# A change to a kernel

A Trainium2 kernel in Tile. Each change is traced through the code before it is run; then its result is given, and at the end why.

## The inputs

From the reference program:

~~~python
D_MODEL = 1024
BATCH = 1
SEQ = 512
DEPTH = 1
CHUNK = 64
EPS = 1e-6
HG_HEADS = 8
HG_DK = 128
HG_DV = D_MODEL // HG_HEADS
HG_WIDTH_K = HG_HEADS * HG_DK
HG_WIDTH_V = HG_HEADS * HG_DV
GDN_QK_HEADS = 8
GDN_V_HEADS = 16
GDN_DK = 128
GDN_DV = 128
GDN_WIDTH_K = GDN_QK_HEADS * GDN_DK
GDN_WIDTH_V = GDN_V_HEADS * GDN_DV
CONV_K = 4
D_FF = 2816
IN_SIZES = (HG_WIDTH_K, HG_WIDTH_K, HG_WIDTH_V, HG_WIDTH_V,
            GDN_WIDTH_K, GDN_WIDTH_K, GDN_WIDTH_V, GDN_V_HEADS, GDN_V_HEADS, GDN_WIDTH_V,
            D_MODEL, D_MODEL)
IN_WIDTH = sum(IN_SIZES)
kernel_name = "hgrn2_gdn_gated_macaron_block"
_drawn_inputs = setup_inputs
def setup_inputs(seed: int = 0) -> dict:
    key = jax.random.key(seed)
    ks = jax.random.split(key, 20)
    f32 = jnp.float32
    L = DEPTH
    def dense(k, shape):
        return jax.random.normal(k, shape, f32) * shape[-2] ** -0.5
    def gain(k, shape):
        return 1.0 + 0.05 * jax.random.normal(k, shape, f32)
    A = jax.random.uniform(ks[8], (L, GDN_V_HEADS), f32, 1.0, 16.0)
    dt = jnp.exp(jax.random.uniform(ks[9], (L, GDN_V_HEADS), f32, math.log(1e-3), math.log(1e-1)))
    dt_bias = dt + jnp.log(-jnp.expm1(-dt))
    return {
        "x": jax.random.normal(ks[0], (BATCH, SEQ, D_MODEL), f32),
        "ffn1_norm": gain(ks[1], (L, D_MODEL)),
        "ffn1_w_in": dense(ks[2], (L, D_MODEL, 2 * D_FF)),
        "ffn1_w_out": dense(ks[3], (L, D_FF, D_MODEL)),
        "mix_norm": gain(ks[4], (L, D_MODEL)),
        "w_in": dense(ks[5], (L, D_MODEL, IN_WIDTH)),
        "hgrn_lb_logits": 0.5 * jax.random.normal(ks[6], (L + 1, HG_WIDTH_K), f32),
        "hgrn_out_norm": gain(ks[7], (L, HG_DV)),
        "gdn_conv_w": 0.5 * jax.random.normal(ks[10], (L, CONV_K, 2 * GDN_WIDTH_K + GDN_WIDTH_V), f32),
        "gdn_a_log": jnp.log(A),
        "gdn_dt_bias": dt_bias,
        "gdn_out_norm": gain(ks[11], (L, GDN_DV)),
        "w_branch_hgrn": dense(ks[12], (L, HG_WIDTH_V, D_MODEL)),
        "w_branch_gdn": dense(ks[13], (L, GDN_WIDTH_V, D_MODEL)),
        "w_out": dense(ks[14], (L, D_MODEL, D_MODEL)),
        "ffn2_norm": gain(ks[15], (L, D_MODEL)),
        "ffn2_w_in": dense(ks[16], (L, D_MODEL, 2 * D_FF)),
        "ffn2_w_out": dense(ks[17], (L, D_FF, D_MODEL)),
        "final_norm": gain(ks[18], (D_MODEL,)),
    }
def setup_inputs(seed=0):
    import zlib
    import numpy as np
    out = dict(_drawn_inputs(seed))
    spreads = {}
    factors = {'hgrn_lb_logits': 3.155, 'hgrn_out_norm': 3.602, 'gdn_out_norm': 3.592, 'ffn2_norm': 3.122}
    for name, (base, spread) in spreads.items():
        noise = np.random.default_rng([zlib.crc32(name.encode()), seed]).standard_normal(out[name].shape)
        drawn = base * np.exp(spread * noise) if base else spread * noise
        out[name] = __import__('jax').numpy.asarray(drawn.astype(out[name].dtype))
    for name, factor in factors.items():
        out[name] = (out[name] * factor).astype(out[name].dtype)
    return out
~~~

## The kernel

This version passes the check below. Parts that the changes do not touch are left out, as marked.

~~~python
from contextlib import ExitStack, nullcontext
import numpy as np
import concourse.bass as bass
import concourse.tile as tile
from concourse import mybir
F32 = mybir.dt.float32
F32R = mybir.dt.float32r
I32 = mybir.dt.int32
AF = mybir.ActivationFunctionType
ALU = mybir.AluOpType
PSUM = bass.MemoryType.PSUM
DRAM = bass.MemoryType.DRAM
P = 128
T = 512
NT = T // P
D = 1024
KD = D // P
FF = 2816
KF = FF // P
EPS = 1e-6
HH = 8
QH = 8
VH = 16
C_F1, C_MX, C_F2, C_FN, C_HN, C_GN, C_LB, C_CV = 0, 8, 16, 24, 32, 33, 34, 50
C_N = C_CV + 32 * 4
LEVELS = (1, 2, 4, 8, 16)
DENSE = (
    "F0 Q0 F1 Q1 B0 F2 Q2 F3 Q3 B1 D0 F4 Q4 F5 Q5 B2 F6 Q6 F7 Q7 B3 "
    "k0 q0 k1 q1 y0 y1 y2 y3 v0 v1 y4 y5 y6 y7 k2 q2 v2 v3 z0 z1 k3 q3 v4 v5 z2 z3 k4 q4 v6 v7 z4 z5 "
# ... lines 30 to 37 stand in the diff
KEEP = 2
STAY = (15,)
CONVS = 7
SLACK = 0.8
LAG = dict(raw=3.5, gb=6.5, nb=6, m=7, out=5, back=6)
EASE = 2.5
LANES = {"a": 2, "b": 2, "d": 1, "e": 1}
class Desk:
    def __init__(self, **places):
        self.left, self.at, self.idle, self.now = dict(places), {}, {}, 0.0
        self.busy, self.asked, self.cur = [], [], None
    def start(self, rank, gen):
# ... lines 50 to 52 left out
    def fire(self, event):
        self.at[event] = self.cur.t
    def put(self, tag, n=1):
        self.left[tag] += n
    def resume(self, th):
        was, self.cur = self.cur, th
        th.want = next(th.gen, None)
        if th.want is not None:
# ... lines 61 to 63 left out
            elif th.want[0] == "use":
                self.busy.append(th)
            else:
                self.asked.append(th)
        self.cur = was
    def settle(self):
        again = True
        while again:
            again = False
            for th in sorted(self.asked, key=lambda th: th.rank):
                kind, *what = th.want
                if kind == "on" and all(e in self.at for e in what):
                    th.t = max([th.t] + [self.at[e] + 0.1 for e in what])
                elif kind == "get" and self.left[what[0]] >= what[1]:
                    self.left[what[0]] -= what[1]
# ... lines 79 to 85 left out
    def run(self):
        self.settle()
        while self.busy:
            ready = {}
            for th in self.busy:
                e = th.want[1]
                r = th.t + (SLACK if e == "PE" and th.rank[0] < 9 else 0)
                ready.setdefault(e, []).append((r, th))
            t, e = min((max(self.idle.get(e, 0.0), min(r for r, _ in w)), e) for e, w in ready.items())
            th = min((th for r, th in ready[e] if r <= t), key=lambda th: th.want[3:] or th.rank)
            self.now = t
            self.idle[e] = th.t = t + th.want[2]
            self.busy.remove(th)
            self.resume(th)
            self.settle()
        assert not self.asked, [(th.rank, th.want) for th in self.asked]
def body(tc, xT, cst, sqc, hmask, dta, w1o, w1a, w2a, wt, wn, wab, wbh, wbg, wo, w1b, w2b, yT, dbg=None):
    nc = tc.nc
    pe, act, dve, pool, sp = nc.tensor, nc.scalar, nc.vector, nc.gpsimd, nc.sync
    ctx = ExitStack()
    cp = ctx.enter_context(tc.tile_pool(name="cp", bufs=1))
    wp = ctx.enter_context(tc.tile_pool(name="wp", bufs=1))
    psd = ctx.enter_context(tc.tile_pool(name="psd", bufs=2, space=PSUM))
    psc = ctx.enter_context(tc.tile_pool(name="psc", bufs=1, space=PSUM))
    dr = ctx.enter_context(tc.tile_pool(name="dr", bufs=1, space=DRAM))
    cp.tile([P, 96], F32, name="edge")
    h = cp.tile([P, KD, T], F32, name="h")
    uh = cp.tile([P, KD, T], F32R, name="uh")
    ul = cp.tile([P, KD, T], F32R, name="ul")
    acc = cp.tile([P, T], F32, name="acc")
    rbc = cp.tile([P, T], F32, name="rbc")
    cs = cp.tile([P, 256], F32, name="cs")
    sq = cp.tile([P, 3, P], F32, name="sq")
    ident, tri, strict = sq[:, 0], sq[:, 1], sq[:, 2]
    hm = cp.tile([P, 5, 64], F32, name="hm")
    dtab = cp.tile([P, 32], F32, name="dtab")[:16, :2]
    ones = cp.tile([P, P], F32, name="ones")
    dve.memset(ones, 1.0)
    mhalf = cp.tile([P, 16], F32, name="mhalf")
    dve.memset(mhalf, -0.5)
    rcols = cp.tile([P, 16], F32, name="rcol")
    rcol, rhalf = rcols[:, 0:4], rcols[:, 8:12]
    def slab(src):
        f = src.shape[-1]
        lo = wp.tile([P, 512], F32R, tag="wlo", name="wlo", bufs=WB)
        hi = wp.tile([P, 512], F32R, tag="whi", name="whi", bufs=WB)
        raw = wp.tile([P, 512], F32, tag="raw", name="raw", bufs=RB)
        sp.dma_start(raw[:, :f], src)
        with tc.high_priority():
            act.copy(hi[:, :f], raw[:, :f])
            dve.tensor_tensor(lo[:, :f], raw[:, :f], hi[:, :f].bitcast(F32), op=ALU.subtract)
        return hi, lo
    def mm3(pt, ah, al, bh, bl, first, last):
        pe.matmul(pt, ah, bh, start=first, stop=False)
        pe.matmul(pt, ah, bl, start=False, stop=False)
        pe.matmul(pt, al, bh, start=False, stop=last)
    def dense(src, nk, xs, m=P, n=T, lane=None):
        if lane is None:
            pt = psd.tile([P, T], F32, tag="mm", name="pmm")
        else:
            pt = psc.tile([P, T], F32, tag="p" + lane, name="pmm", bufs=LANES[lane])
        k = 0
        while k < nk:
            w = min(512 // m, nk - k)
            hi, lo = slab(src[:, k * m:(k + w) * m])
            for i in range(w):
                a, b = xs(k + i)
                mm3(pt[:m, :n], hi[:, i * m:(i + 1) * m], lo[:, i * m:(i + 1) * m], a, b,
                    k + i == 0, k + i == nk - 1)
            k += w
        return pt
    def ux(k):
        return uh[:, k], ul[:, k]
    def prep(kt, c0):
        g = cs[:, c0 + kt:c0 + kt + 1]
# ... lines 161 to 167 stand in the diff
        s = pl.tile([P, T], F32, tag=tag, name="sqt", bufs=bufs)
        act.activation(s, h[:, kt], AF.Square)
# ... lines 170 to 230 stand in the diff
                sp.dma_start(spill[d], h[:, d])
            if c0 is not None:
                prep(d, c0)
# ... lines 234 to 321 stand in the diff
                              start=True, stop=True)
                act.copy(rbc[:, c], pb[:, :256])
# ... lines 324 to 345 stand in the diff
    pe, act, dve, pool, sp = nc.tensor, nc.scalar, nc.vector, nc.gpsimd, nc.sync
    cs, ident, tri, strict, hm, ones, mhalf = (e[k] for k in ("cs", "ident", "tri", "strict", "hm", "ones", "mhalf"))
    uh, ul, rbc, rcols, rcol, rhalf, h = (e[k] for k in ("uh", "ul", "rbc", "rcols", "rcol", "rhalf", "h"))
    psc, dr, dense, slab, wp, mm3, ux, hd, dbg = (
        e[k] for k in ("psc", "dr", "dense", "slab", "wp", "mm3", "ux", "hd", "dbg"))
    wt, wn, wab, wbh, wbg, wo, dta, psd = (e[k] for k in ("wt", "wn", "wab", "wbh", "wbg", "wo", "dtab", "psd"))
    def ps(name, lane="d"):
        return psc.tile([P, T], F32, tag="p" + lane, name=name, bufs=LANES[lane])
    def v3(ap, a):
        return ap.rearrange("p (a b) -> p a b", a=a)
    def bc(ap, n):
        return ap.unsqueeze(2).to_broadcast([ap.shape[0], ap.shape[1], n])
    def mid(ap, n):
        return ap.unsqueeze(1).to_broadcast([ap.shape[0], n, ap.shape[1]])
    def alloc(tag, bufs):
        def f(name, shape=(P, T), dt=F32):
            return mp.tile(list(shape), dt, tag=tag, name=name, bufs=bufs)
        return f
    op = [alloc(f"op{i}", 1) for i in range(8)]
    ta = alloc("ta", TA)
    tm = alloc("tm", 6)
    places = {}
    for size, names in ((1024, "n2:2 gz:2 fs:1 ut:1"), (512, "kn:3 gm:1 qm:2 gb:2 ln:1 at:4 vb:4 t64:2 on:2"),
# ... lines 369 to 374 left out
    lb0, lb1 = cs[:, C_LB:C_LB + 8], cs[:, C_LB + 8:C_LB + 16]
    lm = mp.tile([P, 8, 8], F32, name="lm")
    dve.tensor_tensor(lm[:, 0], lb0, lb1, op=ALU.max)
    dve.tensor_tensor(lm[:, 1], lb0, lm[:, 0], op=ALU.subtract)
    dve.tensor_tensor(lm[:, 2], lb1, lm[:, 0], op=ALU.subtract)
    act.activation(lm[:, 1:3], lm[:, 1:3], AF.Exp)
    dve.tensor_tensor(lm[:, 3], lm[:, 1], lm[:, 2], op=ALU.add)
    dve.reciprocal(lm[:, 3], lm[:, 3])
    cf = mp.tile([P, 8, 8], F32, name="cf")
# ... lines 384 to 386 left out
    dve.tensor_tensor(cf[:, 0], lm[:, 4], cf[:, 1], op=ALU.add)
# ... lines 388 to 491 left out
        dve.tensor_tensor(qs, pt, rbc, op=ALU.mult)
# ... lines 493 to 495 left out
        act.activation(th, qs, AF.Tanh, scale=0.5)
# ... lines 497 to 503 left out
    def h_f(i, pt):
# ... lines 505 to 507 left out
        fs = ta("fs")
        dve.tensor_tensor(fs, pt, rbc, op=ALU.mult)
        D.put("mm")
        yield A(512)
        act.activation(fs, fs, AF.Tanh, scale=0.5)
# ... lines 513 to 529 left out
    def h_head(i):
# ... lines 531 to 542 left out
        pd = [ps("pd", ln_), ps("pd2", ln_)]
# ... lines 544 to 549 left out
        at = place("on", "ah", (P, NT, P), 8)
# ... lines 551 to 574 left out
        fl, held = f, "at"
# ... lines 576 to 591 left out
                pl_ = ps("pl", ln_)
# ... lines 593 to 671 left out
        on = place(tag_o, "hon", (P, NT, P), 4)
# ... lines 673 to 682 left out
        dve.tensor_tensor(rho, rho, rcol, op=ALU.mult)
# ... lines 684 to 692 left out
        pt = ps("pt")
# ... lines 694 to 699 left out
        act.activation(oh, pt, AF.Copy, scale=gn)
        yield V(560)
        dve.scalar_tensor_tensor(ol, pt, gn, oh.bitcast(F32), op0=ALU.mult, op1=ALU.subtract)
# ... lines 703 to 726 left out
        act.activation(th, y, AF.Tanh, scale=0.5)
# ... lines 728 to 756 left out
        pt = ps("ptk", "e")
# ... lines 758 to 856 left out
        vb = G["vb"][u % 3 * 2 + i]
        yield T_(.5)
        pt = ps("ptv", "e")
# ... lines 860 to 886 left out
        lo, hi = slice(0, 64), slice(64, 128)
# ... lines 888 to 937 left out
        kq, kn, at, ut, sm = (st[k] for k in ("kq", "kn", "at", "ut", "sm"))
        vb = G["vb"][u % 3 * 2:u % 3 * 2 + 2]
# ... lines 940 to 983 left out
            pw = ps("pw", "b")
# ... lines 985 to 1071 left out
        dve.tensor_tensor(g, pt, rbc, op=ALU.mult)
        D.put("mm")
        yield A(512)
        act.activation(g, g, AF.Tanh, scale=0.5)
# ... lines 1076 to 1084 left out
        dve.tensor_tensor(o, pt, rbc, op=ALU.mult)
# ... lines 1086 to 1088 left out
        act.activation(g, o, AF.Tanh, scale=0.5)
# ... lines 1090 to 1100 left out
    def gate(key, g, t, o):
        yield "get", "thg", 1
        yield A(300)
        th = places["thg"]("thg", (P, 256))
        act.activation(th, o, AF.Tanh, scale=rhalf[:, t:t + 1])
        yield V(256)
        dve.scalar_tensor_tensor(g[:, t], th, 1.0, o, op0=ALU.add, op1=ALU.mult)
        D.put("thg")
        D.put("mm")
        if t == 3:
            D.fire(key)
    def operand(k, wait, get, make):
        yield "on", *wait
        if get:
            yield "get", get, 2
        yield "on", ("od", k), *([("so", k - 2)] if k > 10 else [])
        yield "get", "ta", 1
        yield S
        og = ta("og")
        sp.dma_start(og, od[k])
        yield "lag", LAG["back"]
        if k > 8:
            yield "on", "projected"
        yield *A(512), 1
        a, b = so[k] = make()
        act.copy(a, og)
        yield *V(512), 1
        dve.tensor_tensor(b, og, a.bitcast(F32), op=ALU.subtract)
        D.put("ta")
        D.fire(("so", k))
# ... lines 1131 to 1156 left out
        dve.scalar_tensor_tensor(g, g, 1.0, pts[d], op0=ALU.add, op1=ALU.mult)
# ... lines 1158 to 1182 left out
                    pts[d] = psd.tile([P, T], F32, tag="mm", name="pmm")
# ... lines 1184 to 1189 left out
    so, ms, pts = [None] * VH, [None] * 8, {}
    stay = dict.fromkeys(STAY)
    wbgs = [(d, q) for q in range(4) for d in (0, 1)] + [(d, q) for d in range(2, 8) for q in range(4)]
    G = {"kq": [hv[:, i].rearrange("p (c a b) -> p c a b", c=NT, a=2) for i in range(3)]}
    st = [{} for _ in range(8)]
    hq, hf, hv_, hg_ = {}, {}, {}, {}
    pl = lambda n, shape: places[n]("g" + n, shape)
    ex = lambda i, *shape: op[i](f"x{i}", shape)
    tb, big, col = (P, NT, P), (P, 2, NT, P), (P, 256)
    def claim(name, tag, n, shape, zero=False):
# ... lines 1200 to 1211 left out
    def second():
        yield "on", "decays"
        yield "use", "POOL", 1.0
        G["ut1"] = hv[:, 3].rearrange("p (s b) -> p s b", s=8)
        pool.memset(G["ut1"], 0.0)
        D.fire(("ut", 1))
# ... lines 1218 to 1236 left out
    todo = [(w[0], int(w[1:])) for w in DENSE.split()]
    gates = [("t", i) for i in range(16)]
    line, made, convs = [], {}, [x for x in todo if x[0] in "qkv"]
    def weights(k, i):
# ... lines 1241 to 1244 left out
        src = wbh[i] if k == "y" else wt[{"Q": 0, "F": 8, "q": 16, "k": 24, "v": 32, "t": 48, "z": 64}[k] + i]
# ... lines 1246 to 1262 left out
    def loader():
        n = 0
        while todo or gates:
# ... lines 1266 to 1273 left out
            for q, src in enumerate(weights(*x)):
# ... lines 1275 to 1277 left out
                raw = wp.tile([P, 512], F32, tag="raw", name="raw", bufs=RB)
# ... lines 1279 to 1281 left out
        for d, q in wbgs:
            yield "get", "raw", 1
            yield S
            raw = wp.tile([P, 512], F32, tag="raw", name="raw", bufs=RB)
# ... lines 1286 to 1291 left out
    def maker(key, raw):
        yield "lag", LAG["raw"]
        (k, i), q = key
        if k == "D":
            yield "get", "w", 1
            ab = [wp.tile([P, 512], F32R, tag=n, name=n, bufs=WB) for n in ("wlo", "whi")]
            for x, r in zip(ab, (raw[:, :256], raw[:, 256:])):
                hi, lo = (x.rearrange("p (k a b) -> p a k b", a=2, b=64)[:, a] for a in range(2))
# ... lines 1300 to 1308 left out
        if k == "B" and q in EXTRA[i]:
            yield "get", f"wx{q // 2}", 1
            yield A(512)
            hi, lo = extra(q // 2)
        else:
            yield "get", "w", 1
            yield A(512)
            lo = wp.tile([P, 512], F32R, tag="wlo", name="wlo", bufs=WB)
            hi = wp.tile([P, 512], F32R, tag="whi", name="whi", bufs=WB)
        act.copy(hi, raw)
        yield V(512)
        dve.tensor_tensor(lo, raw, hi.bitcast(F32), op=ALU.subtract)
# ... lines 1321 to 1324 left out
    def product():
        for n in range(len(todo) + len(gates) + len(line)):
# ... lines 1327 to 1340 left out
                            pt = psd.tile([P, T], F32, tag="mm", name="pnat")
# ... lines 1342 to 1354 left out
                        pt = psd.tile([P, T], F32, tag="mm", name="pmm")
# ... lines 1356 to 1363 left out
            for q in range(2):
                yield "on", ("slab", (x, q))
                hi, lo = made[x, q]
# ... lines 1367 to 1372 left out
                        pt = psd.tile([P, T], F32, tag="mm", name="pmm")
# ... lines 1374 to 1389 left out
    def norm():
        acc = e["acc"]
# ... lines 1392 to 1394 left out
        pt = ps("pst")
# ... lines 1396 to 1406 left out
        dve.tensor_scalar(rhalf, rcol, 0.5, None, op0=ALU.mult)
        yield "get", "d", 1
        yield T_(.9)
        pb = ps("pbc")
# ... lines 1411 to 1415 left out
        D.fire("rbc")
# ... lines 1417 to 1424 left out
    for name, tag, n, shape in (("kn", "kn", 3, tb), ("qm", "qm", 2, tb), ("n2", "n2", 2, big),
                                ("gz", "gz", 2, (P, NT, 256)), ("at", "at", 4, tb), ("vb", "vb", 4, tb),
                                ("m", "fs", 1, (P, 32, 32)), ("t0", "ft", 1, (P, 32, 8)), ("t12", "ln", 1, (P, 2, 32, 8)), ("x", "x", 1, col),
                                ("we", "we", 1, col), ("w", "w", 1, col)):
        D.start((6, 0), claim(name, tag, n, shape))
    D.start((6, 0), claim("ut", "ut", 1, (P, 8, P), True))
    D.start((6, 0), claim("t64", "t64", 2, (P, 4, 64), True))
    D.start((6, 0), second())
    D.start((6, 0), more())
# ... lines 1434 to 1440 left out
    homes = [([("E", 7)], "gb", two("gb", "gb")), ([("R", 4)], None, two("at", "at")),
             ([("N", 7)], None, two("gm", "qm")), ([("R", 5)], None, two("at", "at")), ([("I", 6)], None, one("n2")),
             ([("P", 7)], None, one("fs")), ([("K", 6)], None, one("ut")), ([("I", 7)], None, one("n2")),
             ([("I", 7)], None, two("t64", "t64"))]
    homes += [([], None, lambda i=i: (uh[:, i], ul[:, i])) for i in range(5)]
    for k, (wait, get, make) in enumerate(homes):
        D.start((7, k), operand(k, wait, get, make))
    for d in range(8):
        D.start((6, d, 1), merged(d))
    with tc.manual_schedule(engines={x.engine for x in (pe, act, dve, pool, sp)}):
        D.run()
    if dbg is not None and "og" in dbg:
        for i in range(16):
            sp.dma_start(dbg["og"][:, i], od[i])
    for d in range(8):
        hr = ta("hr")
# ... lines 1457 to 1463 stand in the diff
    k, n = w.shape
    return np.ascontiguousarray(w.reshape(k // P, P, n // P, P).transpose(2, 1, 0, 3)).reshape(n // P, P, k)
def _pairs(w):
    k, n = w.shape
    return np.ascontiguousarray(w.reshape(k // P, P, n // 256, 256).transpose(2, 1, 0, 3)).reshape(n // 256, P, 2 * k)
def layout(i):
    f = {k: np.asarray(v) for k, v in i.items()}
    x = f["x"].reshape(T, D)
    per = lambda v: v.reshape(-1, P).T
    conv = f["gdn_conv_w"][0]
    cst = np.concatenate([
# ... lines 1475 to 1477 left out
        conv.reshape(4, 32, P).transpose(2, 1, 0).reshape(P, 128)], axis=1)
    a = np.arange(P)
    sqc = np.stack([np.eye(P), a[:, None] <= a[None, :], a[None, :] < a[:, None]], 1)
    hmask = np.zeros((P, 9, 64))
    for l, hh in enumerate(LEVELS):
        g, b = np.divmod(np.arange(64), hh)
        hmask[:, l] = (a[:, None] >= 2 * hh * g) & (a[:, None] < 2 * hh * g + hh)
    eye4 = np.eye(32).reshape(32, 8, 4).transpose(2, 0, 1)
    hmask[:, 5:] = np.tile(np.repeat(eye4, 8, axis=0), (4, 1, 1)).reshape(P, 4, 64)
    w_in = f["w_in"][0]
    off = np.cumsum([0, 1024, 1024, 1024, 1024, 1024, 1024, 2048, 16, 16, 2048, 1024, 1024])
    part = [w_in[:, off[j]:off[j + 1]] for j in range(12)]
    wt = np.concatenate([_cols(part[j]) for j in (0, 1, 4, 5, 6, 10, 11, 9)])
    vg = np.stack([_pairs(part[j]).reshape(4, P, KD, 256) for j in (2, 3)], 3)
    wn = vg.reshape(4, P, 2, 2048).transpose(0, 2, 1, 3).reshape(8, P, 2048)
    wab = np.zeros((D, 64), np.float32)
    wab[:, 0:16] = part[7]
    wab[:, 32:48] = part[8]
    def ffn(n):
        wi, wo = f[f"ffn{n}_w_in"][0], f[f"ffn{n}_w_out"][0]
        c = _cols(wi)
        return np.stack([c[:KF], c[KF:]], 1), _cols(wo)
    w1a, w2a = ffn(1)
    w1b, w2b = ffn(2)
# ... lines 1502 to 1508 stand in the diff
    return {k: np.ascontiguousarray(v, dtype=np.float32) for k, v in out.items()}
def kernel(**inputs):
    import concourse.bacc as bacc
    from concourse.bass_utils import run_bass_kernel_spmd
    arrays = layout(inputs)
    nc = bacc.Bacc("TRN2", target_bir_lowering=False, num_devices=1, dynamic_dma_scratch_size=8192)
    args = [nc.dram_tensor(n, a.shape, F32, kind="ExternalInput").ap() for n, a in arrays.items()]
    args.append(nc.dram_tensor("yT", (P, KD, T), F32, kind="ExternalOutput").ap())
    with tile.TileContext(nc, schedule_with_timeline_sim=True) as tc:
        body(tc, *args)
    r = run_bass_kernel_spmd(nc, [arrays], core_ids=[0])
    y = r.results[0]["yT"]
    return np.ascontiguousarray(y.transpose(2, 1, 0)).reshape(1, T, D)
~~~

## The check

Each version is built for the chip and then run in the instruction-level simulator with its race detector on. The run must end, and the outputs must be finite and agree with the reference within bounds. A version can fail by a data race, a semaphore race, a deadlock, NaN or inf, wrong values, a read of memory that it has not written, or a refusal by the build. The simulator fills memory that was never written with NaN and refuses most reads of bytes that still belong to an earlier tile. Tile gives a tile its slot at its first write; tiles of one tag take their slots in the order in which the code first writes them, while other ready work may be reordered; a deadlock over slots is found when the kernel is built.

## Change 1, to the kernel above

~~~diff
--- before.py
+++ after.py
@@ -30,8 +30,9 @@
     "k5 q5 v8 v9 z6 z7 k6 q6 v10 v11 z8 z9 k7 q7 v12 v13 z10 z11 v14 v15 z12 z13 z14 z15 "
 )
 MERGE = (None, None, "a", "a", "b", "b", None, None)
-LATE = 1
 WB = 6
+RW, SW = 6, 4
+ORDER = [*range(4, 11), *range(12, 22), 0, 1, 2, 3, 11]
 EXTRA = ((1, 3, 5, 7), (1, 3, 5, 7), (1, 3, 5, 7), (5, 7))
 TA = 6
 RB = 3
@@ -161,7 +162,7 @@
         act.activation(uh[:, kt], h[:, kt], AF.Copy, scale=g)
         dve.scalar_tensor_tensor(ul[:, kt], h[:, kt], g, uh[:, kt].bitcast(F32),
                                  op0=ALU.mult, op1=ALU.subtract)
-    def sqacc(kt, pl, tag="sqt", bufs=2, add=pool):
+    def sqacc(kt, pl, tag="sw", bufs=SW, add=pool):
         if kt == 0:
             act.activation(acc, h[:, kt], AF.Square)
             return None
@@ -170,61 +171,271 @@
         if kt < KD - 1:
             add.tensor_tensor(acc, acc, s, op=ALU.add)
         return s
-    def stats(pl, last, between=lambda: None):
-        pt = psc.tile([P, T], F32, tag="pd", name="pst")
-        for i in range(NT):
-            c = slice(i * P, (i + 1) * P)
-            pe.matmul(pt[:, i:i + 1], acc[:, c], ones[:, :1], start=True, stop=False)
-            pe.matmul(pt[:, i:i + 1], last[:, c], ones[:, :1], start=False, stop=True)
-        root(pl, pt[:, :4], rcol)
-        between()
-        pb = psc.tile([P, T], F32, tag="pd", name="pbc")
-        for i in range(NT):
-            pe.matmul(pb[:, i * P:(i + 1) * P], rcol[:, i:i + 1].to_broadcast([P, P]), ident,
-                      start=True, stop=True)
-        act.copy(rbc, pb)
+    def stats(pl, last):
+        def sums():
+            pt = psc.tile([P, T], F32, tag="pd", name="pst")
+            for i in range(NT):
+                c = slice(i * P, (i + 1) * P)
+                pe.matmul(pt[:, i:i + 1], acc[:, c], ones[:, :1], start=True, stop=False)
+                pe.matmul(pt[:, i:i + 1], last[:, c], ones[:, :1], start=False, stop=True)
+            root(pl, pt[:, :4], rcol)
+        def spread():
+            pb = psc.tile([P, T], F32, tag="pd", name="pbc")
+            for i in range(NT):
+                pe.matmul(pb[:, i * P:(i + 1) * P], rcol[:, i:i + 1].to_broadcast([P, P]), ident,
+                          start=True, stop=True)
+            act.copy(rbc, pb)
+        return sums, spread
     def root(pl, ss, out):
         n = ss.shape[1]
         v = pl.tile([P, 4], F32, name="msq", bufs=1)
         dve.tensor_scalar(v[:, :n], ss, 1.0 / D, EPS, op0=ALU.mult, op1=ALU.add)
         pool.tensor_tensor(out, v[:, :n], mhalf[:, :n], op=ALU.pow)
-    def ffn(w1, w2, c0, after, late=0, lead=None, last=None):
-        with tc.tile_pool(name="ff", bufs=1) as fp:
-            gh = fp.tile([P, KF, T], F32R, name="gh")
-            gl = fp.tile([P, KF, T], F32R, name="gl")
-            early, ahead = [], []
+    class Raw:
+        def __init__(self, src, readers=1, fast=False):
+            self.src, self.left, self.fast = src, readers, fast
+    class Unit:
+        def __init__(self, raws, operand, run, comb=None, drop=()):
+            self.raws, self.operand, self.run, self.comb, self.drop = raws, operand, run, comb, drop
+    def plain(src, nk, xs, where, n=T):
+        held = {}
+        def unit(k):
+            w_ = min(4, nk - k)
+            raw = Raw(src[:, k * P:(k + w_) * P])
+            def run(hi, lo):
+                if k == 0:
+                    held["pt"] = where()
+                for i in range(w_):
+                    c = slice(i * P, (i + 1) * P)
+                    mm3(held["pt"][:, :n], hi[:, c], lo[:, c], *xs(k + i), k + i == 0, k + i == nk - 1)
+            return Unit([raw], lambda: raw.tile[:, :w_ * P], run, drop=(raw,))
+        return [unit(k) for k in range(0, nk, 4)], held
+    def stream(units, fp, early, hooks, posts):
+        waiting = [r for u in units for r in u.raws]
+        sent = {False: [], True: []}
+        todo = {n: 0 for n in ("comb", "cast", "low")}
+        parts = [None] * len(units)
+        def loads():
+            while waiting:
+                r = waiting[0]
+                n = sent[r.fast]
+                m = RW if r.fast else RB
+                if len(n) >= m and n[-m].left:
+                    break
+                r.tile = fp.tile([P, T], F32, name="rw", bufs=RW) if r.fast else \
+                    wp.tile([P, T], F32, tag="raw", name="raw", bufs=RB)
+                sp.dma_start(r.tile[:, :r.src.shape[-1]], r.src)
+                n.append(waiting.pop(0))
+        def ahead(comb, cast, low):
+            while todo["low"] < min(low, len(units)):
+                i = todo["low"]
+                x, hi, lo = parts[i]
+                dve.tensor_tensor(lo, x, hi.bitcast(F32), op=ALU.subtract)
+                for r in units[i].drop:
+                    r.left -= 1
+                todo["low"] += 1
+            loads()
+            while todo["comb"] < min(comb, len(units)):
+                if units[todo["comb"]].comb:
+                    units[todo["comb"]].comb()
+                    loads()
+                todo["comb"] += 1
+            while todo["cast"] < min(cast, len(units)):
+                i = todo["cast"]
+                x = units[i].operand()
+                f = x.shape[-1]
+                lo = wp.tile([P, 512], F32R, tag="wlo", name="wlo", bufs=WB)[:, :f]
+                hi = wp.tile([P, 512], F32R, tag="whi", name="whi", bufs=WB)[:, :f]
+                act.copy(hi, x)
+                parts[i] = x, hi, lo
+                todo["cast"] += 1
+            loads()
+        loads()
+        for i in range(early):
+            ahead(i + 1, i + 1, i)
+        ahead(early, early, early)
+        for t, u in enumerate(units):
+            for f in hooks.get(t, ()):
+                f()
+            u.run(*parts[t][1:])
+            for f in posts.get(t, ()):
+                f()
+            ahead(min(t, todo["cast"]) + WB + 3, min(t + WB + 1, todo["cast"] + 2), min(t + WB, todo["cast"]))
+        assert not waiting
+    def fast(w, p, xo, fp, at, posts, gate):
+        src = lambda n, q: w[ORDER[p], n][:, q * 512:(q + 1) * 512]
+        a11, a21, a22, a12 = (Raw(src(*x), r, True) for x, r in (((0, 0), 3), ((1, 0), 2), ((1, 1), 2), ((0, 1), 2)))
+        v, one = {}, (slice(0, 256), slice(256, 512))
+        def comb(n, x, y, op):
+            def f():
+                a, b = (z.tile if isinstance(z, Raw) else v[z] for z in (x, y))
+                v[n] = fp.tile([P, T], F32, name="sw", bufs=SW)
+                pool.tensor_tensor(v[n], a, b, op=op)
+                for z in (x, y):
+                    if isinstance(z, Raw):
+                        z.left -= 1
+            return f
+        def prod(o, c, new=None):
+            def run(hi, lo):
+                if new:
+                    v["pt"] = psc.tile([P, T], F32, tag="p" + new, name="px", bufs=LANES[new]) if new != "m" else \
+                        psd.tile([P, T], F32, tag="mm", name="px")
+                for i in range(4):
+                    k = slice(i * P, (i + 1) * P)
+                    mm3(v["pt"][:, one[c]], hi[:, k], lo[:, k], xo[o][0][:, i], xo[o][1][:, i], i == 0, i == 3)
+            return run
+        def sums(n, add, twice=False):
+            t, pt = fp.tile([P, T], F32, name=n, bufs=2 if n == "fa" else 1), v["pt"]
+            t2, p2, add = (x.rearrange("p (a t) -> p a t", t=256) for x in (t, pt, add))
+            dve.tensor_tensor(t2, p2, add.to_broadcast([P, 2, 256]) if twice else add, op=ALU.add)
+            return t
+        def f0():
+            v["p1"] = fp.tile([P, 256], F32, name="p1", bufs=2)
+            act.copy(v["p1"], v["pt"][:, one[0]])
+        def f2():
+            v["ua"] = sums("fa", v["p1"], True)
+        def f3():
+            act.activation(v["ua"][:, one[1]], v["ua"][:, one[1]], AF.Silu)
+        def f4():
+            v["uu"] = sums("uu", v["ua"][:, one[0]], True)
+            v["vb"] = fp.tile([P, 256], F32, name="vb", bufs=2)
+            dve.tensor_tensor(v["vb"], v["pt"][:, one[1]], v["uu"][:, one[0]], op=ALU.add)
+        def f6():
+            v["uc"] = sums("uc", v["uu"])
+        def f7():
+            act.activation(v["uc"][:, one[1]], v["uc"][:, one[1]], AF.Silu)
+        def f8():
+            ua, uc = v["ua"], v["uc"]
+            gate(p, (ua[:, one[1]], uc[:, one[1]]), (uc[:, one[0]], v["vb"]))
+        for t, f in ((0, f0), (2, f2), (3, f3), (4, f4), (6, f6), (7, f7), (8, f8)):
+            posts.setdefault(at + t, []).append(f)
+        raw = lambda x: lambda: x.tile
+        of = lambda n: lambda: v[n]
+        s1, s2 = comb("s1", a21, a22, ALU.add), comb("s2", "s1", a11, ALU.subtract)
+        return [
+            Unit([a11, a21], raw(a11), prod(0, 0, "m"), drop=(a11,)),
+            Unit([a22, a12], of("s2"), prod(2, 0, "a"), lambda: (s1(), s2())),
+            Unit([], raw(a12), prod(3, 1), drop=(a12,)),
+            Unit([], of("s1"), prod(1, 1, "b")),
+            Unit([], of("s3"), prod(4, 0), comb("s3", a11, a21, ALU.subtract)),
+            Unit([], of("s4"), prod(5, 1, "m"), comb("s4", a12, "s2", ALU.subtract)),
+            Unit([], raw(a22), prod(6, 0), drop=(a22,))]
+    def operands(c0, xs, rooms, steps, posts):
+        xn = rooms["a"]
+        t1, t2 = (rooms["b"][:, 5 + 2 * i:7 + 2 * i].rearrange("p a (b t) -> p (a b) t", t=256) for i in range(2))
+        xo = [[xs[:, 4 * o + 2 * i:4 * o + 2 * i + 2].rearrange("p a (b t) -> p (a b) t", t=256) for i in range(2)]
+              for o in range(7)]
+        b11, b12 = xn[:, :4, :256], xn[:, :4, 256:]
+        b21, b22 = xn[:, 4:, :256], xn[:, 4:, 256:]
+        what = {0: b11, 1: t1, 2: t2, 3: b21, 4: t1, 5: b22, 6: t2}
+        high = lambda o: lambda: act.copy(xo[o][0], what[o])
+        low = lambda o: lambda: dve.tensor_tensor(xo[o][1], what[o], xo[o][0].bitcast(F32), op=ALU.subtract)
+        less = lambda eng, t, x, y: lambda: eng.tensor_tensor(t, x, y, op=ALU.subtract)
+        scaled = lambda k: lambda: dve.scalar_tensor_tensor(xn[:, k], h[:, k], cs[:, c0 + k:c0 + k + 1], rbc,
+                                                            op0=ALU.mult, op1=ALU.mult)
+        work = ((scaled(0), scaled(1)), (scaled(2), scaled(3), less(pool, t1, b12, b11), high(0)),
+                (low(0), scaled(4)), (scaled(5), scaled(6), scaled(7)), (less(dve, t2, b22, t1), high(2), high(3)),
+                (low(2), low(3), high(1)), (low(1), less(pool, t1, b22, b12), less(pool, t2, b21, t2), high(4)),
+                (low(4), high(5)), (low(5), high(6)), (low(6),))
+        for t, fs in zip(steps, work):
+            posts.setdefault(t, []).extend(fs)
+        return xo
+    def ffn(w1, w2, c0, after, slow, lead=None, last=None):
+        with tc.tile_pool(name="ff", bufs=1) as fp, \
+                tc.manual_schedule(engines={x.engine for x in (pe, act, dve, pool, sp)}):
+            room = lambda n, m, dt=F32: fp.tile([P, m, T], dt, tag="room" + n, name="room" + n)
+            rooms = dict(a=room("a", 8), b=room("b", 9))
+            xs = fp.tile([P, 28, T], F32R, name="xs")
+            units, posts, hooks = [], {}, {}
+            on = lambda t, f: posts.setdefault(t, []).append(f)
+            mm = lambda: psd.tile([P, T], F32, tag="mm", name="pmm")
+            pa = lambda: psc.tile([P, T], F32, tag="pa", name="pmm", bufs=LANES["a"])
+            def gate(p, a, b):
+                g = rooms["b"][:, p] if p < 9 else rooms["a"][:, p - 9] if p < 17 else \
+                    fp.tile([P, T], F32, name="g", bufs=1)
+                for x, y, c in zip(a, b, (slice(0, T),) if len(a) == 1 else (slice(0, 256), slice(256, 512))):
+                    dve.tensor_tensor(g[:, c], x, y, op=ALU.mult)
+                if p >= 17:
+                    hi, lo = uh[:, 24 - p], ul[:, 24 - p]
+                    act.copy(hi, g)
+                    dve.tensor_tensor(lo, g, hi.bitcast(F32), op=ALU.subtract)
+            def scale(pt, n, t=None):
+                t = fp.tile([P, T], F32, name=n, bufs=2 if n == "fa" else 1) if t is None else t
+                dve.tensor_tensor(t, pt, rbc, op=ALU.mult)
+                return t
+            def columns(p, pts, inplace=None):
+                v = {}
+                def first():
+                    v["a"] = scale(pts[0](), "fa", inplace and pts[0]())
+                def second():
+                    b = scale(pts[1](), "uc", inplace and pts[1]())
+                    act.activation(v["a"], v["a"], AF.Silu)
+                    gate(p, (v["a"],), (b,))
+                return first, second
+            done = 0
             if lead is not None:
-                early, ahead = opening(w1, fp)
-            for j in range(len(early) // 2, late):
-                for n in ("fa", "fb"):
-                    early.append(fp.tile([P, T], F32, name=n, bufs=3))
-                    act.copy(early[-1], dense(w1[j, len(early) % 2 ^ 1], KD, ux))
-            if lead is not None:
+                pts, s = opening(fp)
                 lead()
-            for j in range(KF):
-                if j < late:
-                    pa, pb = a, b = early[2 * j:2 * j + 2]
-                    if lead is not None and j:
-                        a, b = (fp.tile([P, T], F32, name=n, bufs=3) for n in ("fa", "fb"))
-                    dve.tensor_tensor(a, pa, rbc, op=ALU.mult)
-                    dve.tensor_tensor(b, pb, rbc, op=ALU.mult)
-                else:
-                    pa = ahead.pop(0) if ahead else dense(w1[j, 0], KD, ux)
-                    a = fp.tile([P, T], F32, name="fa", bufs=3)
-                    dve.tensor_tensor(a, pa, rbc, op=ALU.mult)
-                    pb = ahead.pop(0) if ahead else dense(w1[j, 1], KD, ux)
-                    b = fp.tile([P, T], F32, name="fb", bufs=3)
-                    dve.tensor_tensor(b, pb, rbc, op=ALU.mult)
-                act.activation(a, a, AF.Silu)
-                dve.tensor_tensor(a, a, b, op=ALU.mult)
-                act.copy(gh[:, j], a)
-                dve.tensor_tensor(gl[:, j], a, gh[:, j].bitcast(F32), op=ALU.subtract)
+                sums, spread = stats(fp, s)
+                hooks[0], hooks[1] = [sums], [spread]
+                for p in range(2):
+                    first, second = columns(p, [lambda x=x: x for x in pts[2 * p:2 * p + 2]], not p or None)
+                    on(p + 1, first)
+                    on(p + 1, second)
+                done, start = 2, 2
+            else:
+                sums, spread = stats(fp, rbc)
+                hooks[1], hooks[2] = [sums], [spread]
+                start = 3
+            for p in range(done, slow):
+                us = []
+                for n in range(2):
+                    x, held = plain(w1[ORDER[p], n], KD, ux, pa if lead is None and p == 0 else mm)
+                    units += x
+                    us.append((len(units) - 1, held))
+                f = columns(p, [lambda x=x: x["pt"] for _, x in us])
+                for (t, _), g in zip(us, f):
+                    on(max(t, start - 1), g)
+            xo = operands(c0, xs, rooms, [*range(start, start + 10)], posts)
+            for p in range(slow, KF):
+                units += fast(w1, p, xo, fp, len(units), posts, gate)
+            end = len(units)
+            go, moved = [None] * KF, [None] * KF
+            freed = [xs[:, k] for o in (0, 2, 3, 1, 4, 5, 6) for k in range(4 * o, 4 * o + 4)]
+            def part(p):
+                def f():
+                    if p == 9:
+                        rb = room("b", 9, F32R)
+                        freed.extend(rb[:, k] for k in range(9))
+                    hi, lo = freed.pop(0), freed.pop(0)
+                    g = rooms["b"][:, p] if p < 9 else rooms["a"][:, p - 9]
+                    act.copy(hi, g)
+                    dve.tensor_tensor(lo, g, hi.bitcast(F32), op=ALU.subtract)
+                    go[ORDER[p]] = moved[ORDER[p]] = hi, lo
+                return f
+            for p in range(17):
+                on(end - 6 + p if p < 6 else end + (p - 6) // 3, part(p))
+            for p in range(17, KF):
+                go[ORDER[p]] = moved[ORDER[p]] = uh[:, 24 - p], ul[:, 24 - p]
+            def move():
+                ra = room("a", 8, F32R)
+                freed.extend(ra[:, k] for k in range(8))
+                for p in range(17, KF):
+                    moved[ORDER[p]] = freed.pop(0), freed.pop(0)
+                    for x, y in zip(moved[ORDER[p]], go[ORDER[p]]):
+                        pool.tensor_copy(x, y.bitcast(F32))
             for d in range(KD if last is None else KD - 1):
-                pt = dense(w2[d], KF, lambda k: (gh[:, k], gl[:, k]))
-                dve.scalar_tensor_tensor(h[:, d], pt, 0.5, h[:, d], op0=ALU.mult, op1=ALU.add)
-                after(d, fp)
+                x, held = plain(w2[d], KF, lambda k, d=d: go[k] if d < 2 else moved[k], mm)
+                units += x
+                def close(d=d, held=held):
+                    dve.scalar_tensor_tensor(h[:, d], held["pt"], 0.5, h[:, d], op0=ALU.mult, op1=ALU.add)
+                    after(d, fp)
+                on(len(units) - 1, close)
+                if d == 0 and last is None:
+                    on(len(units) - 1, move)
             if last is not None:
-                last(gh, gl, fp)
+                last(go, fp, units, on)
+            stream(units, fp, 3, hooks, posts)
     def nextnorm(c0, spill=None, defer=False, **sqt):
         def after(d, pl):
             if spill is not None:
@@ -234,88 +445,73 @@
             if defer and d == KD - 1:
                 act.activation(rbc, h[:, d], AF.Square)
                 return
-            s = sqacc(d, pl, **sqt)
-            if d == KD - 1:
-                stats(pl, s)
+            sqacc(d, pl, **sqt)
         return after
-    def opening(w, pl):
-        with tc.manual_schedule(engines={x.engine for x in (pe, act, dve, pool, sp)}):
-            raws = {}
-            def fetch(eng, kt, c=slice(0, 512)):
-                if kt not in raws:
-                    raws[kt] = wp.tile([P, 512], F32, tag="raw", name="raw", bufs=RB)
-                eng.dma_start(raws[kt][:, c], w1o[kt, :, c])
-            act.dma_start(cs[:, :C_N], cst)
-            fetch(act, 0, slice(0, 256))
-            act.activation(rbc[:, :1], ones[:, :1], AF.Silu)
-            sp.dma_start(h[:, 0], xT[:, 0])
-            fetch(sp, 0, slice(256, 512))
-            for kt in range(1, KD):
-                sp.dma_start(h[:, kt], xT[:, kt])
-                fetch(sp, kt)
-                if kt == 4:
-                    sp.dma_start(sq, sqc)
-            pw = psc.tile([P, T], F32, tag="pe", name="pwarm", bufs=LANES["e"])
-            for i in range(11):
-                pe.matmul(pw[:, :P], ones, ones, start=True, stop=True)
-            pts = [psd.tile([P, T], F32, tag="mm", name="pmm") for _ in range(2)]
-            pts += [psc.tile([P, T], F32, tag="pa", name="pmm", bufs=LANES["a"]) for _ in range(2)]
-            for kt in range(KD):
-                prep(kt, C_F1)
-                lo = wp.tile([P, 512], F32R, tag="wlo", name="wlo", bufs=WB)
-                hi = wp.tile([P, 512], F32R, tag="whi", name="whi", bufs=WB)
-                for c in (slice(0, 256), slice(256, 512)) if kt == 0 else (slice(0, 512),):
-                    act.copy(hi[:, c], raws[kt][:, c])
-                    dve.tensor_tensor(lo[:, c], raws[kt][:, c], hi[:, c].bitcast(F32), op=ALU.subtract)
-                for o, pt in enumerate(pts):
-                    c = slice(o * P, (o + 1) * P)
-                    mm3(pt, hi[:, c], lo[:, c], uh[:, kt], ul[:, kt], kt == 0, kt == KD - 1)
-                if kt:
-                    sqacc(kt - 1, pl, add=dve)
-            s = sqacc(KD - 1, pl)
-            slabs = [slab(w[2, 0][:, :512])]
-            out = []
-            for pt, n in zip(pts, ("fa", "fb")):
-                out.append(pl.tile([P, T], F32, name=n, bufs=3))
-                act.copy(out[-1], pt)
-            slabs.append(slab(w[2, 0][:, 512:]))
-            more = []
-            def half(n):
-                if n % 2 == 0:
-                    more.append(psd.tile([P, T], F32, tag="mm", name="pmm"))
-                for i in range(4):
-                    k, c = n % 2 * 4 + i, slice(i * P, (i + 1) * P)
-                    mm3(more[-1], *(x[:, c] for x in slabs[n]), *ux(k), k == 0, k == KD - 1)
-            def between():
-                half(0)
-                slabs.append(slab(w[2, 1][:, :512]))
-            stats(pl, s, between)
-            half(1)
-            slabs.append(slab(w[2, 1][:, 512:]))
-            half(2)
-            half(3)
-        return out + pts[2:], more
+    def opening(pl):
+        raws = {}
+        def fetch(eng, kt, c=slice(0, 512)):
+            if kt not in raws:
+                raws[kt] = wp.tile([P, 512], F32, tag="raw", name="raw", bufs=RB)
+            eng.dma_start(raws[kt][:, c], w1o[kt, :, c])
+        act.dma_start(cs[:, :C_N], cst)
+        fetch(act, 0, slice(0, 256))
+        act.activation(rbc[:, :1], ones[:, :1], AF.Silu)
+        sp.dma_start(h[:, 0], xT[:, 0])
+        fetch(sp, 0, slice(256, 512))
+        for kt in range(1, KD):
+            sp.dma_start(h[:, kt], xT[:, kt])
+            fetch(sp, kt)
+            if kt == 4:
+                sp.dma_start(sq, sqc)
+        pw = psc.tile([P, T], F32, tag="pe", name="pwarm", bufs=LANES["e"])
+        for i in range(11):
+            pe.matmul(pw[:, :P], ones, ones, start=True, stop=True)
+        pts = [psd.tile([P, T], F32, tag="mm", name="pmm") for _ in range(2)]
+        pts += [psc.tile([P, T], F32, tag="pa", name="pmm", bufs=LANES["a"]) for _ in range(2)]
+        for kt in range(KD):
+            prep(kt, C_F1)
+            lo = wp.tile([P, 512], F32R, tag="wlo", name="wlo", bufs=WB)
+            hi = wp.tile([P, 512], F32R, tag="whi", name="whi", bufs=WB)
+            for c in (slice(0, 256), slice(256, 512)) if kt == 0 else (slice(0, 512),):
+                act.copy(hi[:, c], raws[kt][:, c])
+                dve.tensor_tensor(lo[:, c], raws[kt][:, c], hi[:, c].bitcast(F32), op=ALU.subtract)
+            for o, pt in enumerate(pts):
+                c = slice(o * P, (o + 1) * P)
+                mm3(pt, hi[:, c], lo[:, c], uh[:, kt], ul[:, kt], kt == 0, kt == KD - 1)
+            if kt:
+                sqacc(kt - 1, pl, add=dve)
+        s = sqacc(KD - 1, pl)
+        out = []
+        for pt, n in zip(pts, ("fa", "uc")):
+            out.append(pl.tile([P, T], F32, name=n, bufs=2 if n == "fa" else 1))
+            act.copy(out[-1], pt)
+        return out + pts[2:], s
     def lead():
         sp.dma_start(hm, hmask[:, 0:5])
         sp.dma_start(dtab, dta)
-    def last(gh, gl, pl):
+    def last(go, pl, units, on):
         scaled = (1, 3, 5)
-        with tc.tile_pool(name="fo", bufs=1) as fo:
+        def ahead():
             for kt in scaled:
                 act.activation(h[:, kt], h[:, kt], AF.Copy, scale=cs[:, C_FN + kt:C_FN + kt + 1])
-            for q in range(2):
-                c = slice(q * 256, q * 256 + 256)
-                pt = dense(w2b[KD - 1], KF, lambda k: (gh[:, k, c], gl[:, k, c]), n=256)
-                dve.scalar_tensor_tensor(h[:, KD - 1, c], pt[:, :256], 0.5, h[:, KD - 1, c], op0=ALU.mult, op1=ALU.add)
-                s = fo.tile([P, 256], F32, name="s7", bufs=2)
+        on(len(units), ahead)
+        for q in range(2):
+            c = slice(q * 256, q * 256 + 256)
+            x, held = plain(w2b[KD - 1], KF, lambda k, c=c: [x[:, c] for x in go[k]],
+                            lambda: psd.tile([P, T], F32, tag="mm", name="pmm"), 256)
+            units += x
+            def close(q=q, c=c, held=held):
+                dve.scalar_tensor_tensor(h[:, KD - 1, c], held["pt"][:, :256], 0.5, h[:, KD - 1, c],
+                                         op0=ALU.mult, op1=ALU.add)
+                s = pl.tile([P, 256], F32, name="p1", bufs=2)
                 act.activation(s, h[:, KD - 1, c], AF.Square)
                 ps_ = psc.tile([P, T], F32, tag="pd", name="pst")
                 for i in range(2):
                     pe.matmul(ps_[:, i:i + 1], acc[:, (2 * q + i) * P:(2 * q + i + 1) * P], ones[:, :1],
                               start=True, stop=False)
                     pe.matmul(ps_[:, i:i + 1], s[:, i * P:(i + 1) * P], ones[:, :1], start=False, stop=True)
-                r = fo.tile([P, 2], F32, name="rl", bufs=2)
-                root(fo, ps_[:, :2], r)
+                r = pl.tile([P, 16], F32, name="rl", bufs=2)[:, :2]
+                root(pl, ps_[:, :2], r)
                 pb = psc.tile([P, T], F32, tag="pe", name="pbc")
                 for i in range(2):
                     pe.matmul(pb[:, i * P:(i + 1) * P], r[:, i:i + 1].to_broadcast([P, P]), ident,
@@ -324,22 +520,23 @@
                 for kt in range(KD):
                     g = cs[:, C_FN + kt:C_FN + kt + 1]
                     if kt % 2 == 0:
-                        o = fo.tile([P, 2, 256], F32, name="yo", bufs=4)
+                        o = pl.tile([P, T], F32, name="rw", bufs=RW).rearrange("p (a t) -> p a t", a=2)
                     if kt in scaled:
                         pool.tensor_tensor(o[:, 1], h[:, kt, c], rbc[:, c], op=ALU.mult)
                     else:
                         dve.scalar_tensor_tensor(o[:, kt % 2], h[:, kt, c], g, pb[:, :256], op0=ALU.mult, op1=ALU.mult)
                     if kt % 2 == 1:
                         sp.dma_start(yT[:, kt - 1:kt + 1, c], o)
+            on(len(units) - 1, close)
     hd = dr.tile([KD, P, T], F32, name="hd")
-    ffn(w1a, w2a, C_F1, nextnorm(C_MX, hd, defer=True), late=2, lead=lead)
+    ffn(w1a, w2a, C_F1, nextnorm(C_MX, hd, defer=True), 4, lead=lead)
     if dbg is not None and "h1" in dbg:
         sp.dma_start(dbg["h1"], h)
     with tc.tile_pool(name="mp", bufs=1) as mp:
         mixer(tc, mp, locals())
     if dbg is not None and "h2" in dbg:
         sp.dma_start(dbg["h2"], h)
-    ffn(w1b, w2b, C_F2, nextnorm(None), late=LATE, last=last)
+    ffn(w1b, w2b, C_F2, nextnorm(None), 3, last=last)
     ctx.close()
 def mixer(tc, mp, e):
     nc = tc.nc
@@ -1457,7 +1654,7 @@
         sp.dma_start(hr, hd[d])
         pt = dense(wo[d], KD, lambda k: ms[k])
         dve.scalar_tensor_tensor(h[:, d], pt, 0.5, hr, op0=ALU.mult, op1=ALU.add)
-        e["nextnorm"](C_F2, tag="ta", bufs=TA)(d, mp)
+        e["nextnorm"](C_F2, defer=True, tag="ta", bufs=TA)(d, mp)
 def _kpn(w):
     return w.reshape(-1, P, w.shape[1]).transpose(1, 0, 2)
 def _cols(w):
@@ -1502,7 +1699,7 @@
     out = dict(
         xT=_kpn(x.T), cst=cst, sqc=sqc, hmask=hmask,
         dta=np.stack([f["gdn_dt_bias"][0], f["gdn_a_log"][0]], 1),
-        w1o=w1a[:2].reshape(4, P, KD, P).transpose(2, 1, 0, 3).reshape(KD, P, 512),
+        w1o=w1a[ORDER[0]:ORDER[0] + 2].reshape(4, P, KD, P).transpose(2, 1, 0, 3).reshape(KD, P, 512),
         w1a=w1a, w2a=w2a, wt=wt, wn=wn, wab=_kpn(wab).reshape(P, -1),
         wbh=_cols(f["w_branch_hgrn"][0]), wbg=_cols(f["w_branch_gdn"][0]), wo=_cols(f["w_out"][0]),
         w1b=w1b, w2b=w2b)
~~~

### Trace

1. The diff, hunk by hunk.
 - Constants: `LATE` goes; `RW, SW = 6, 4` and `ORDER` (22 entries) arrive.
 - `sqacc` moves to tag `sw`, 4 slots.
 - `stats` now returns two closures over bank tag `pd`.
 - `Raw`, `Unit`, `plain` and `stream` issue units in program order, with rings `raw` (3), `rw` (6), `sw` (4) and `wlo`/`whi` (6).
 - `fast` and `operands` form a seven-product block scheme over `xs` (28 rows) and `rooms` a/b.
 - `ffn` puts the gated columns in rooms, then in `xs`, in retagged rooms and in `uh`/`ul`.
 - `opening` loses its look-ahead; `last` becomes units; the mixer defers its last square to `rbc`; `w1o` starts at `ORDER[0]`.

2. Space. The cp pool holds 384 + 49152 (`h`, `uh`, `ul`) + 4096 + 1024 + 1536 + 1280 + 128 + 512 + 64 + 64 = 58240 B. The wp pool holds 15 × 2048 = 30720. The ff pool holds rooms 34816, `xs` 57344, `rw` 12288, `sw` 8192, `fa` 4096, `uu` 2048, `uc` 2048, `p1` 2048, `vb` 2048, `g` 2048, and `msq` plus `rl` about 160: 127136. The total is 216096. The Trainium skill's SBUF page gives 224 KiB active less DMA scratch; the kernel sets `dynamic_dma_scratch_size=8192`, which leaves 221184 if that size is what is reserved. About 5 KB remain. PSUM is 2+2+2+1+1 = 8 banks.

3. Algebra. `s1`=A21+A22, `s2`=s1−A11, `s3`=A11−A21, `s4`=A12−s2. Operands are B11, t1=B12−B11, t2=B22−t1, B21, B22−B12, B22, and B21−t2. `f2` gives [P6+P1, P2+P1] = [U2, C11]. `f4` adds U2 to [P7, P5], giving [U3, U4], and `vb`=P5+U3=C22. `f6` gives [A22(B21−t2)+U3, P3+U4] = [C21, C12]. `gate` multiplies silu(C11)·C21 and silu(C12)·C22, so both token halves are right.

4. Is every operand ready? In the first ffn `start` is 2 and fast units begin at 8. xo[0] is complete at post 4 and read at 8; xo[2] and xo[3] at 7, read at 9 and 10; xo[1] at 8, read at 11; xo[4] at 9, read at 12; xo[5] at 10, read at 13; xo[6] at 11, read at 14. t1 is overwritten only after `low(1)`, in the same tuple, and t2 after `low(2)`. In the second ffn steps are 3..12 and fast starts at 12. t1/t2 occupy rows 5 to 8 of room b, and gate 5 writes row 5 long afterwards.

5. Is `rbc` ready for the scaling? The first ffn has `sums` in hook 0 and `spread` in hook 1, and the earliest `first` is post 1. The second has hooks 1 and 2, with `max(t, start - 1)` = 2. The deferred square sits in `rbc`, is read by `sums`, and only then is overwritten. `acc` gets rows 0 to 6 from `sqacc`.

6. `raw` ring. `loads` requires `n[-m].left` to be zero, so each old reader is emitted before the slot's next write. Could a comb reach a `Raw` with no `tile`? First ffn: after `early`, low=3 and cast=3; t=0 makes cast 5; t=1 makes low 5, so slow raws through 7 load, then six fast ones. That same call reaches comb count 10, unit 9, needing a11, a21, a22: present, with nothing to spare. In the second, unit 13's comb comes at t=5 with low=11, which admits all 12 slow raws.

7. `rw` steady state. a22 of the next column needs a11's `left` at zero: its three readers are the low pass, `s2` and `s3`. `s3` (unit at+4) is emitted by t=at−4 and the low pass by then too or soon after; unit at+8's comb comes at t=at. a12 needs a21 (`s1`, `s3`), also done. a11 needs a22 two columns back, dropped at about that column's at+1. Reader counts 3, 2, 2, 2 match the decrements.

8. `sw` ring. The next `s1` at t=at replaces the old one, whose last reader is unit at+3; the low pass has run through at+5. `s2` is last read by `s4` and unit at+1; `s3` and `s4` are replaced at t=at+3 and at+4, after their low passes. `wlo`/`whi`: the cast after unit t reaches index t+6, replacing unit t, already run.

9. PSUM rings and `fa`/`uc`. Mm tiles at units 0, 2, 4, 6 are read at posts 1, 3, 5, 7; unit 8 reuses unit 4's bank and unit 13 reuses unit 6's. Later columns read theirs at at and at+6. Two products share a bank, and the second's `start=True` clears the whole bank's bits. By the PSUM page of the Trainium skill only bits clear, not data, and the first half is already complete. Post 1 finishes column 0 in place, then takes the second `fa`; post 2's `fa` replaces the finished one. `uc` from the opening is released at post 1 before post 2 rewrites it.

10. Second-stage operands. ORDER puts k=0..3 at p=17..20 and k=11 at p=21, in `uh` rows 7 to 3. Gate 20 ends at post end−6; gate 21 at end+1, and unit end+2 reads k=11. Parts 0..5 run at end−6..end−1, parts 15 and 16 at end+3, before unit end+5. Part 0 takes xs rows of xo[0], last read at unit end−7; part 2 at end−4 takes xo[2], last read at end−6; part 4 at end−2 takes xo[3], read at end−5.

11. Retagged rooms. 28 xs rows serve parts 0..13; part 14 first writes the new room b, after part 8's read of the old. Room a's last read is part 16 at end+3, and `move` comes at end+5. It needs ten rows: three left in b plus eight in a. d=0 and 1 read `go`, d≥2 reads `moved`, so `prep(3)` may overwrite `uh` row 3. `pool.tensor_copy` runs SBUF to SBUF into an F32R tile, with values already rounded.

12. Opening and tail. The `sp` queue blocks on raw slots, but the reads that free them depend only on earlier loads. `w1o` holds columns 4 and 5, matching ORDER[0] and [1]. In `last`, `rw` tiles serve as output pairs after every weight load has been consumed, and both halves of each are written before the DMA. `h` rows 1, 3, 5 are scaled after their closes and squares.

13. Weighing. No fault was found. The riskiest new access is the comb of unit 9 on just-loaded tiles, closed by `loads()` after the low pass in `ahead`; next is the 5 KB space margin. The block scheme costs a little precision, yet hi/lo splitting keeps each product near fp32. The forecast is that the version will pass.

Verdict before the run: it passes the check (chance of passing: 85 in 100).

### Result

The version passed the check.

## Why change 1 passed

A near version deadlocked:

~~~text
DeadlockException: Deadlock detected!
Tile raw_393 (needed by I-394, InstDMACopy from kernel.py::227) is waiting for a slot of tag 'raw' (without tag= or offset=, a tile's tag is its name) of pool 'wp' (bufs=3); all of that tag's slots are held by raw_320, raw_326, raw_332.
Tile uc_385 (needed by I-386, InstTensorTensor from kernel.py::364) is waiting for a slot of tag 'uc' (without tag= or offset=, a tile's tag is its name) of pool 'ff' (bufs=1); all of that tag's slots are held by uc_306.
If the tiles on a line above must be live at the same time, raise bufs= for their tag or give some of them another tag.
[cut]
~~~

From that version to this one:

~~~diff
--- before.py
+++ after.py
@@ -364,10 +364,10 @@
                 dve.tensor_tensor(t, pt, rbc, op=ALU.mult)
                 return t
-            def columns(p, pts):
+            def columns(p, pts, inplace=None):
                 v = {}
                 def first():
-                    v["a"] = scale(pts[0](), "fa")
+                    v["a"] = scale(pts[0](), "fa", inplace and pts[0]())
                 def second():
-                    b = scale(pts[1](), "uc")
+                    b = scale(pts[1](), "uc", inplace and pts[1]())
                     act.activation(v["a"], v["a"], AF.Silu)
                     gate(p, (v["a"],), (b,))
@@ -380,5 +380,5 @@
                 hooks[0], hooks[1] = [sums], [spread]
                 for p in range(2):
-                    first, second = columns(p, [lambda x=x: x for x in pts[2 * p:2 * p + 2]])
+                    first, second = columns(p, [lambda x=x: x for x in pts[2 * p:2 * p + 2]], not p or None)
                     on(p + 1, first)
                     on(p + 1, second)
~~~

The tightest point is column 0 of the first `ffn`. `opening` leaves its two sums in SBUF tiles named `fa` (two slots) and `uc` (one slot), and `columns` must scale both by `rbc`.

In the near version, `b = scale(pts[1](), "uc")` made a new `uc` tile whose first write, `dve.tensor_tensor(t, pt, rbc, op=ALU.mult)`, reads the old one. The only slot cannot be freed before that read, and the read belongs to the instruction that waits for the slot. The message shows this: I-386, an InstTensorTensor, needs `uc_385` while `uc_306` holds the tag. The `raw_393` line is likely a consequence: under the manual schedule the later DVE subtractions, which end reads of `raw` tiles, stand behind I-386.

Now column 0 passes `not p or None`, which is True. `inplace and pts[1]()` hands the opening's own tile to `scale`, so no slot is asked for. For p = 1 the argument is None, so a fresh tile is taken. Its source is PSUM, and `uc_306` is finished after column 0's `gate`.

The rule comes from the message and Tile's slot rule: a tile gets its slot at its first write. `fa` is safe too. Column 0 stays in place, column 2 takes the second slot at post 1, and column 1 reuses the first at post 2.

The trace in hindsight. The forecast was right. Step 9 decided it: "Post 1 finishes column 0 in place", with `uc` released before post 2. It did not say that a fresh `uc` tile there would wait on itself. Recounts hold: 216096 B, leaving about 5 KB; comb count 10 at t=1; ten rows needed by `move`, eleven free.

Step 12 is false in "after every weight load has been consumed". At the q=0 close, the six units of q=1 have not run: four already have their slabs split, but the `raw` tiles of the last two still have reads to come. Only the fast loads, which own the `rw` slots, are finished.

The pass settles the space margin of step 2, the slot rings of steps 6 to 9 and the retagged rooms of step 11 for the build and simulator. A chip run is not run.

To carry over. When a value left in a one-slot tag is scaled into a new tile of the same tag, check whether the new tile's first write reads the old tile. If it does, the slot can never be freed; an in-place write or another slot avoids the deadlock.
